# A change to a kernel

A Trainium2 kernel in raw Bass for eight cores. Each change is traced through the code before it is run; then its result is given, and at the end why.

## The inputs

From the reference program:

~~~python
D_MODEL = 1024
BATCH = 8
SEQ = 8192
DEPTH = 1
DEC_BATCH = 32
DEC_SEQ = 2048
PAST_LEN = 128
D_MIX = D_MODEL
D_FOURIER = D_MIX // 4
N_FOURIER_GROUPS = 4
FOURIER_GROUP_DIM = D_FOURIER // N_FOURIER_GROUPS
D_ATTN = D_MIX - D_FOURIER
HEAD_DIM = 64
N_HEADS = D_ATTN // HEAD_DIM
D_PROJ = D_FOURIER + 3 * D_ATTN
D_FF = 2816
WINDOW_DILATIONS = ((128, 1), (512, 4), (2048, 16))
RADIUS = 64
ROPE_THETA = 10000.0
RMS_EPS = 1e-6
MASK_VALUE = -1e30
kernel_name = "hybrid_fnet_dilated_attn_macaron_encoder"
def setup_inputs(seed: int = 0) -> dict:
    key = jax.random.key(seed)
    ks = jax.random.split(key, 20)
    f32 = jnp.float32
    def w(k, shape, fan_in):
        return jax.random.normal(k, shape, f32) * (fan_in ** -0.5)
    def gain(k, shape):
        return 1.0 + 0.02 * jax.random.normal(k, shape, f32)
    return {
        "x_prompt": jax.random.normal(ks[0], (BATCH, SEQ, D_MODEL), f32),
        "x_sample": jax.random.normal(ks[1], (DEC_BATCH, DEC_SEQ, D_MODEL), f32),
        "ffn1_norm": gain(ks[2], (DEPTH, D_MODEL)),
        "ffn1_w_gate": w(ks[3], (DEPTH, D_MODEL, D_FF), D_MODEL),
        "ffn1_w_up": w(ks[4], (DEPTH, D_MODEL, D_FF), D_MODEL),
        "ffn1_w_down": w(ks[5], (DEPTH, D_FF, D_MODEL), D_FF),
        "mix_norm": gain(ks[6], (DEPTH, D_MODEL)),
        "w_in": w(ks[7], (DEPTH, D_MODEL, D_PROJ), D_MODEL),
        "fourier_w": w(ks[8], (DEPTH, N_FOURIER_GROUPS, FOURIER_GROUP_DIM, FOURIER_GROUP_DIM), FOURIER_GROUP_DIM),
        "fourier_out_norm": gain(ks[9], (DEPTH, D_FOURIER)),
        "attn_out_norm": gain(ks[10], (DEPTH, D_ATTN)),
        "w_out": w(ks[11], (DEPTH, D_MIX, D_MODEL), D_MIX),
        "ffn2_norm": gain(ks[12], (DEPTH, D_MODEL)),
        "ffn2_w_gate": w(ks[13], (DEPTH, D_MODEL, D_FF), D_MODEL),
        "ffn2_w_up": w(ks[14], (DEPTH, D_MODEL, D_FF), D_MODEL),
        "ffn2_w_down": w(ks[15], (DEPTH, D_FF, D_MODEL), D_FF),
        "final_norm": gain(ks[16], (D_MODEL,)),
    }
~~~

## The kernel

This version passes the check below. Parts that the changes do not touch are left out, as marked.

~~~python
import contextlib
import math
import numpy as np
import ml_dtypes
import concourse.bass as bass
import concourse.mybir as mybir
from concourse.bass_utils import run_bass_kernel_spmd
F32 = mybir.dt.float32
BF16 = mybir.dt.bfloat16
AF = mybir.ActivationFunctionType
ALU = mybir.AluOpType
D = 1024
DFF = 2816
NF = DFF // 128
T = 512
# ... lines 16 to 26 left out
class Sched:
# ... lines 28 to 31 left out
        self.eng = {}
# ... lines 33 to 42 left out
    def buf(self, name, dram=False):
        self.nbuf += 1
        b = Buf(f"{name}_{self.nbuf}", dram)
        if not dram:
            self.allbufs.append(b)
        return b
    def barrier(self):
        for en in self.eng:
            self.wait_all(en, self.allbufs)
        self.allbufs = [b for b in self.allbufs if b.name.startswith("ps") or b.name.startswith("consts")]
# ... lines 53 to 78 left out
    def op(self, en, fn, reads=(), writes=(), sig=True):
        e = self.eng[en]
        if en != "pe":
            for b in writes:
                assert all(b is not p for p in self.pe_pr), f"write to {b.name} while PE read pending"
                assert all(b is not p for p in self.pe_pw), f"write to {b.name} while PE write pending"
            for b in reads:
                assert all(b is not p for p in self.pe_pw), f"read of {b.name} while PE write pending"
        self._deps(e, reads, writes)
        inst = fn(e["h"])
        if en == "pe" and not sig:
            self.pe_pr.extend(reads)
            self.pe_pw.extend(writes)
            return inst
        e["cnt"] += 1
        inst.then_inc(self.sems[e["sn"]], 1)
        sn, v = e["sn"], e["cnt"]
        rl, wl = list(reads), list(writes)
        if en == "pe":
            rl += self.pe_pr
            wl += self.pe_pw
            self.pe_pr = []
            self.pe_pw = []
        for b in rl:
            b.r[sn] = v
        for b in wl:
            b.w = {sn: v}
            b.r = {}
        return inst
    def dma(self, en, out, in_, sb, reads=(), writes=()):
# ... lines 109 to 114 left out
        if sb.dsem is not None and any(b is sb for b in writes) and sb.dsem in sb.w:
# ... lines 116 to 120 left out
        if sb.dsem is None:
            sb.dsem = "d_" + sb.name
# ... lines 123 to 137 left out
    def wait_all(self, en, bufs):
        e = self.eng[en]
        deps = {}
        for b in bufs:
            for sn, v in list(b.w.items()) + list(b.r.items()):
                if deps.get(sn, 0) < v:
                    deps[sn] = v
        self._emit_waits(e, deps)
# ... lines 146 to 149 left out
    smax = max(seqs)
# ... lines 151 to 164 left out
    for S in sorted(set(seqs)):
        n2 = S // 128
        k1 = np.arange(128)[:, None]
        s2 = np.arange(n2)[None, :]
        tw = 2 * np.pi * (k1 * s2) / float(S)
# ... lines 170 to 174 left out
        w2 = np.zeros((128, n2), np.float32)
# ... lines 176 to 187 left out
    sel = np.zeros((36, 6, 128), np.float32)
# ... lines 189 to 194 left out
class Builder:
    def __init__(self, seqs, consts, phases=(1, 2, 3, 4, 5, 6), debug=False):
        self.seqs = list(seqs)
        self.TOK = sum(seqs)
        self.NT = self.TOK // T
        self.consts = consts
        self.phases = phases
# ... lines 202 to 208 left out
    def dscr(self, name, shape, dt, out=False):
        kind = "ExternalOutput" if (out or self.debug) else "Internal"
        t = self.nc.dram_tensor(name, list(shape), dt, kind=kind).ap()
        self.dram[name] = t
        return t
    def sb(self, st, name, shape, dt):
        return st.enter_context(self.nc.sbuf_tensor(name, list(shape), dt))
    def build(self):
        nc = self.nc
        TOK = self.TOK
# ... lines 219 to 221 left out
        for pre in ("f1", "f2"):
# ... lines 223 to 226 left out
        self.w_out = i_("w_out", [D, D])
        self.fw_pad = i_("fw_pad", [2, 128, 256])
        self.gains = i_("gains", [128, 40])
        cin = {}
        for k, v in self.consts.items():
            cin[k] = i_("c_" + k, v.shape, BF16 if v.dtype == ml_dtypes.bfloat16 else F32)
        self.cin = cin
        self.x1T = self.dscr("x1T", [D, TOK], F32)
        self.qT = self.dscr("qT", [768, TOK], BF16)
        self.kT = self.dscr("kT", [768, TOK], BF16)
        self.vaug = self.dscr("vaug", [6, TOK, 192], BF16)
        self.ab = self.dscr("ab", [TOK, 512], BF16)
# ... lines 239 to 246 stand in the diff
            self.S = S = Sched(nc, es)
            self.B = {n: S.buf(n, dram=True) for n in
                      ("x1T", "qT", "kT", "vaug", "ab", "zs", "fT", "oT", "dens", "rdens", "x2T", "yT")}
            self.g_sb = self.sb(es, "g_sb", [128, 40], F32)
            self.ones = self.sb(es, "ones", [128, 128], BF16)
            self.epsb = self.sb(es, "epsb", [128, 1], F32)
            self.Bc = S.buf("consts")
# ... lines 254 to 256 left out
            pp = [es.enter_context(nc.psum_tensor(f"ps{i}", [128, 2, 512], F32)) for i in range(4)]
            self.pd = pp
            self.ps = [pp[i // 2][:, i % 2, :] for i in range(8)]
            self.Bps = [S.buf(f"ps{i}") for i in range(8)]
            self.Bpd = [S.buf("psd0"), S.buf("psd1")]
            if 1 in self.phases:
                self.ffn_phase("f1", self.xT, None, self.x1T, self.B["x1T"], 0, None)
# ... lines 264 to 274 stand in the diff
            S.wait_all("pool", list(self.B.values()))
        return nc
    def emit_norm(self, xt, xbuf, gc0, out_t, out_buf, sq, sqb, rstd, rstdb, pbank, nchunks=8, c0=0,
                  inv_n=1.0 / 1024, mul_eng=("dve",), oc0=None):
        S = self.S
        pn = self.ps[pbank]
        pb = self.Bps[pbank]
        W = xt.shape[-1]
        for ci in range(nchunks):
# ... lines 284 to 290 left out
        S.op("act", lambda e: e.activation(out=rstd[:, 0:W], in_=pn[:, 0:W], func=AF.Sqrt,
                                           bias=self.epsb[:], scale=inv_n),
             reads=[pb, self.Bc], writes=[rstdb])
        S.op("dve", lambda e: e.reciprocal(out=rstd[:, 0:W], in_=rstd[:, 0:W]), reads=[rstdb], writes=[rstdb])
        for ci in range(nchunks):
            c = c0 + ci
            en = mul_eng[ci % len(mul_eng)]
# ... lines 298 to 302 left out
    def ffn_phase(self, pre, src, srcbuf, dst, dstbuf, gcol, fin_gcol):
        S = self.S
        nc = self.nc
        NT = self.NT
        with contextlib.ExitStack() as st:
# ... lines 308 to 310 left out
            xin = [self.sb(st, pre + f"xin{i}", [128, 8, T], F32) for i in range(2)]
# ... lines 312 to 342 left out
            def load(i):
                S.dma("sp", xin[i % 2][:], srcv[:, :, i * T:(i + 1) * T], Bx[i % 2],
                      reads=([srcbuf] if srcbuf is not None else []), writes=[Bx[i % 2]])
            sq8 = self.sb(st, pre + "sq8", [128, 8, T], BF16)
# ... lines 347 to 381 left out
            def store(i):
                S.dma("sp", dstv[:, :, i * T:(i + 1) * T], xin[i % 2][:], Bx[i % 2],
                      reads=[Bx[i % 2]], writes=[dstbuf])
# ... lines 385 to 424 left out
                def mm(d, f0, f1):
                    py, by = self.ps[(4, 5, 7)[d % 3]], self.Bps[(4, 5, 7)[d % 3]]
                    for f in range(f0, f1):
                        S.op("pe", lambda e, f=f, d=d, py=py: e.matmul(
                            py[:], lhsT=wd[:, hf * 11 + f, d * 128:(d + 1) * 128], rhs=a[:, f, :],
                            start=(f == 0), stop=(f == 10)),
                            reads=[Bwd[pc(hf * 11 + f)], Ba[1 if f == 10 else 0]], writes=[by], sig=(f == 10))
# ... lines 432 to 471 left out
            S.barrier()
    def seq_offsets(self):
        o = 0
        res = []
        for L in self.seqs:
            res.append((o, L))
            o += L
        return res
    def proj_phase(self):
        S = self.S
        NT = self.NT
        cin = self.cin
        with contextlib.ExitStack() as st:
# ... lines 485 to 532 left out
            def load_x(i):
                b = i % 2
                S.dma("sp", xin[b][:], srcv[:, :, i * T:(i + 1) * T], Bx[b], reads=[self.B["x1T"]], writes=[Bx[b]])
# ... lines 536 to 596 left out
            for i in range(NT):
# ... lines 598 to 614 left out
                for c in range(2):
                    bi = (4, 5)[c]
                    for k in range(8):
                        S.op("pe", lambda e, k=k, c=c, bi=bi: e.matmul(
                            self.ps[bi][:], lhsT=win[:, k, c * 128:(c + 1) * 128], rhs=h[:, k, :],
                            start=(k == 0), stop=(k == 7)), reads=[wb(0), Bh], writes=[self.Bps[bi]],
                            sig=(k == 7))
# ... lines 622 to 626 left out
                for tt in range(4):
                    for n, (c0, ncol, hp0, nhp) in enumerate(((0, 512, 0, 4), (512, 256, 4, 2))):
                        bi = (7, 4, 5)[nv % 3]
# ... lines 630 to 643 left out
                for tt in range(4):
                    bi = (6, 7)[tt % 2]
                    pab, bab = self.ps[bi], self.Bps[bi]
                    for c in range(2):
                        S.op("pe", lambda e, c=c, tt=tt, pab=pab: e.matmul(
                            pab[:], lhsT=uT[:, c, tt * 128:(tt + 1) * 128], rhs=mcs[:, c, :],
                            start=(c == 0), stop=(c == 1)), reads=[BuT[c], Bmcs], writes=[bab], sig=(c == 1))
                    S.op("dve", lambda e, tt=tt, pab=pab: e.tensor_copy(out=abo[b][:, tt, :], in_=pab[:]),
                         reads=[bab], writes=[Babo[b]])
                for tt in range(4):
                    S.dma("sp", self.vaug[:, i * T + tt * 128:i * T + (tt + 1) * 128, :].rearrange(
                        "hp p e -> p hp e"), vo[b][:, tt, :, :], Bvo[b], reads=[Bvo[b]], writes=[self.B["vaug"]])
# ... lines 656 to 772 stand in the diff
    def attn_batches(self, L, q0, d):
        QB = 2048
        nqt = L // (128 * d)
        nq = QB // (128 * d)
        t0 = q0 // (128 * d)
        k_lo = max(0, q0 - 1024)
        Lm = L // d
# ... lines 780 to 801 left out
        else:
            for r in range(d):
                for b in range(nq // 2):
# ... lines 805 to 809 left out
                    cb = cell(qa + 2, r, qa + 1, 128)
                    cb.update(s=384, grp=0, o=128, start=False, stop=True)
                    m = 1 if qa == 0 else (2 if qa + 2 == nqt else 0)
                    out.append(dict(cells=[cm, ca, cb], mask=m, evac=[((qa - t0) * 128 * d + r, False)]))
# ... lines 814 to 820 stand in the diff
        nacc = 2
        qs = [self.sb(st, f"p4qs{i}", [128, 2048], BF16) for i in range(2)]
        ks = [self.sb(st, f"p4ks{i}", [128, 4096], BF16) for i in range(2)]
        acc = [self.sb(st, f"p4acc{i}", [128, 2, 2048], F32) for i in range(nacc)]
        vb = [self.sb(st, f"p4vb{i}", [128, 32, 192], BF16) for i in range(2)]
        pt = [self.sb(st, f"p4pt{i}", [128, 2, 512], BF16) for i in range(nslot)]
        mask = self.sb(st, "p4mask", [128, 6, 512], BF16)
        Bk = S.buf("p4c")
# ... lines 829 to 833 left out
        Bpt = [S.buf(f"pt{i}") for i in range(nslot)]
        cnt = dict(b=0, o=0)
        def load_qk(ii):
            o, L, hp, q0 = items[ii]
# ... lines 838 to 843 left out
        def load_v(pi):
            ii, d = divmod(pi, 3)
            d = (1, 4, 16)[d]
            o, L, hp, q0 = items[ii]
# ... lines 848 to 851 left out
            def put(kb, n, m0):
                c0 = (kb - t0) * d * 192
# ... lines 854 to 871 left out
        def stage1(x):
            n = x["n"]
            pst, bst = ps_s[n % len(ps_s)]
            p_, Bp = pt[n % nslot], Bpt[n % nslot]
            ib, d = x["ii"] % 2, x["d"]
            cells = sorted(x["cells"], key=lambda c: c["s"])
            for ci, c in enumerate(cells):
                for X in range(2):
                    hb = 64 * X
                    ksl = ks[ib][hb:hb + 64, c["k"]:c["k"] + 127 * d + 1:d]
                    qsl = qs[ib][hb:hb + 64, c["q"]:c["q"] + (c["n"] - 1) * d + 1:d]
                    S.op("pe", lambda e, X=X, c=c, ksl=ksl, qsl=qsl: e.matmul(
                        pst[:, X, c["s"]:c["s"] + c["n"]], lhsT=ksl, rhs=qsl, start=True, stop=True),
# ... lines 885 to 899 stand in the diff
                for X in range(2):
                    for ci, c in enumerate(cells):
                        S.op("pe", lambda e, X=X, c=c, po=po: e.matmul(
                            po[:, 256 * X + c["o"]:256 * X + c["o"] + c["n"]],
                            lhsT=vt[:, c["v"], 64 * X:64 * X + 128],
                            rhs=p_[:, X, c["s"]:c["s"] + c["n"]], start=c["start"], stop=c["stop"]),
                            reads=[Bv, Bp], writes=[bo], sig=(X == 1 and ci == len(cells) - 1))
                pv = po[:].rearrange("p (x c) -> p x c", x=2)
                if multi:
                    av = acc[ai][:].rearrange("p x (m r) -> p x r m", r=d)[:, :, base:base + 2, :]
                    pv = po[:].rearrange("p (x r m) -> p x r m", x=2, r=2)
                    ba = list(Bacc[ai])
                else:
                    av = acc[ai][:, :, base:base + 255 * d + 1:d]
                    ba = Bacc[ai][base // 512:(base + 255 * d) // 512 + 1]
# ... lines 915 to 917 left out
                else:
                    S.op("dve", lambda e, av=av, pv=pv: e.tensor_tensor(out=av, in0=pv, in1=av, op=ALU.add),
                         reads=[bo] + ba, writes=ba)
        def finish(ii):
            o, L, hp, q0 = items[ii]
            ai = ii % nacc
            a_, ba = acc[ai], Bacc[ai]
            sl = slice(o + q0, o + q0 + 2048)
            for X in range(2):
# ... lines 927 to 933 stand in the diff
            for di, d in enumerate((1, 4, 16)):
                bl = self.attn_batches(L, q0, d)
                for j, x in enumerate(bl):
                    x.update(ii=ii, pi=3 * ii + di, n=len(todo), first=(j == 0), last=(di == 2 and j == len(bl) - 1))
                    todo.append(x)
        load_qk(0)
# ... lines 940 to 1088 stand in the diff
    cols = []
    for v in vecs:
        v = np.asarray(v, np.float32).reshape(-1, 128)
        cols.append(v.T)
    return np.ascontiguousarray(np.concatenate(cols, axis=1))
def prep_shared(inp, seqs):
# ... lines 1095 to 1138 left out
~~~

## The check

Each version is built for the chip and then run in the instruction-level simulator with its race detector on. The run must end, and the outputs must be finite and agree with the reference within bounds. A version can fail by a data race, a semaphore race, a deadlock, NaN or inf, wrong values, a read of memory that it has not written, or a refusal by the build. The simulator fills memory that was never written with NaN and refuses most reads of bytes that still belong to an earlier tile. The race detector takes semaphore waits and drains, with what follows from them, as order. Queue order serves between TensorE's matmuls and transposes, except in the row-tile case below; on another engine it does not order a compute instruction's write after an earlier compute instruction's read, whatever the distance. It also counts as data races, when nothing orders them, two engines on one PSUM bank and 32-partition quadrant, reads included; two matmuls from different row tiles of one tiling mode into one bank and quadrant; and two Pool instructions in which different Q7 cores both read or both write the same 16 partitions, the cores being counted from each operand's start partition. A wait on an engine's compute instruction covers its earlier compute instructions. Most reads of SBUF or PSUM bytes last written under another tensor's name are refused, padding included.

## Change 1, to the kernel above

~~~diff
--- before.py
+++ after.py
@@ -239,8 +239,8 @@
         self.zs = self.dscr("zs", [len(self.seqs), 128, 64, 512], BF16)
         self.fT = self.dscr("fT", [256, TOK], BF16)
         self.oT = self.dscr("oT", [768, TOK], F32)
-        self.dens = self.dscr("dens", [12, TOK], F32)
-        self.rdens = self.dscr("rdens", [36, TOK], BF16)
+        self.dens = self.dscr("dens", [TOK // 2048, 12, 2048], F32)
+        self.rdens = self.dscr("rdens", [TOK // 2048, 36, 2048], BF16)
         self.x2T = self.dscr("x2T", [D, TOK], F32)
         self.yT = self.dscr("yT", [D, TOK], F32, out=True)
         with contextlib.ExitStack() as es:
@@ -264,11 +264,7 @@
             if 2 in self.phases:
                 self.proj_phase()
             if 3 in self.phases:
-                self.fourier_phase()
-            if 4 in self.phases:
-                self.attn_phase()
-            if 5 in self.phases:
-                self.wout_phase()
+                self.mix_phase()
             if 6 in self.phases:
                 self.ffn_phase("f2", self.x2T, self.B["x2T"], self.yT, self.B["yT"], 24, 32)
             S.wait_all("sp", list(self.B.values()))
@@ -656,117 +652,6 @@
                 S.dma("sp", self.ab[sl, :].rearrange("(tt p) e -> p tt e", p=128), abo[b][:], Babo[b],
                       reads=[Babo[b]], writes=[self.B["ab"]])
             S.barrier()
-    def fourier_phase(self):
-        S = self.S
-        cin = self.cin
-        with contextlib.ExitStack() as st:
-            smax = max(self.seqs)
-            ain = [self.sb(st, f"p3ain{i}", [128, 16, 512], BF16) for i in range(2)]
-            zo = [self.sb(st, f"p3zo{i}", [128, 16, 512], BF16) for i in range(2)]
-            zT = [self.sb(st, f"p3zT{i}", [128, 32, 256], BF16) for i in range(2)]
-            fsb = self.sb(st, "p3fsb", [128, 2, smax], BF16)
-            m1 = [self.sb(st, f"p3m{i}", [128, 256], F32) for i in range(4)]
-            w1c = self.sb(st, "p3w1c", [128, 128], BF16)
-            w1ms = self.sb(st, "p3w1ms", [128, 128], BF16)
-            w1mc = self.sb(st, "p3w1mc", [128, 128], BF16)
-            Bk = S.buf("p3c")
-            S.dma("sp", w1c[:], cin["w1c"][:, :], Bk, writes=[Bk])
-            S.dma("sp", w1ms[:], cin["w1ms"][:, :], Bk, writes=[Bk])
-            S.dma("sp", w1mc[:], cin["w1mc"][:, :], Bk, writes=[Bk])
-            tw = {}
-            for L in sorted(set(self.seqs)):
-                n2 = L // 128
-                d_ = {}
-                for nm in ("twc", "tws", "twms"):
-                    d_[nm] = self.sb(st, f"p3{nm}{L}", [128, n2], F32)
-                    S.dma("sp", d_[nm][:], cin[f"{nm}{L}"][:, :], Bk, writes=[Bk])
-                d_["w2"] = self.sb(st, f"p3w2{L}", [128, n2], BF16)
-                S.dma("sp", d_["w2"][:], cin[f"w2_{L}"][:, :], Bk, writes=[Bk])
-                tw[L] = d_
-            Bain = [S.buf("ain0"), S.buf("ain1")]
-            Bzo = [S.buf("zo0"), S.buf("zo1")]
-            BzT = [S.buf("zT0"), S.buf("zT1")]
-            Bf = S.buf("fsb")
-            Bm = [S.buf(f"m{i}") for i in range(4)]
-            fTv = self.fT.rearrange("(c p) t -> p c t", p=128)
-            nch_tot = 0
-            nz = 0
-            mi = 0
-            gi_tot = 0
-            for si, (o, L) in enumerate(self.seq_offsets()):
-                n2 = L // 128
-                d_ = tw[L]
-                abv = self.ab[o:o + L, :].rearrange("(s1 s2) e -> s1 s2 e", s2=n2)
-                for ch in range(n2 // 16):
-                    bb = nch_tot % 2
-                    nch_tot += 1
-                    S.dma("sp", ain[bb][:], abv[:, 16 * ch:16 * ch + 16, :], Bain[bb], reads=[self.B["ab"]],
-                          writes=[Bain[bb]])
-                    for sp_ in range(8):
-                        s2l = 2 * sp_
-                        pre, pim = self.ps[(sp_ % 2) * 2], self.ps[(sp_ % 2) * 2 + 1]
-                        bre, bim = self.Bps[(sp_ % 2) * 2], self.Bps[(sp_ % 2) * 2 + 1]
-                        for j in range(2):
-                            A_ = ain[bb][:, s2l + j, 0:256]
-                            B_ = ain[bb][:, s2l + j, 256:512]
-                            prv = pre[:, j * 256:(j + 1) * 256]
-                            piv = pim[:, j * 256:(j + 1) * 256]
-                            S.op("pe", lambda e, prv=prv, A_=A_: e.matmul(prv, lhsT=w1c[:], rhs=A_, start=True, stop=False),
-                                 reads=[Bain[bb], Bk], writes=[bre], sig=False)
-                            S.op("pe", lambda e, prv=prv, B_=B_: e.matmul(prv, lhsT=w1ms[:], rhs=B_, start=False, stop=True),
-                                 reads=[Bain[bb], Bk], writes=[bre], sig=True)
-                            S.op("pe", lambda e, piv=piv, A_=A_: e.matmul(piv, lhsT=w1ms[:], rhs=A_, start=True, stop=False),
-                                 reads=[Bain[bb], Bk], writes=[bim], sig=False)
-                            S.op("pe", lambda e, piv=piv, B_=B_: e.matmul(piv, lhsT=w1mc[:], rhs=B_, start=False, stop=True),
-                                 reads=[Bain[bb], Bk], writes=[bim], sig=True)
-                        for j in range(2):
-                            s2 = 16 * ch + s2l + j
-                            ma, mb = m1[mi % 4], m1[(mi + 1) % 4]
-                            Bma, Bmb = Bm[mi % 4], Bm[(mi + 1) % 4]
-                            mi += 2
-                            yre = pre[:, j * 256:(j + 1) * 256]
-                            yim = pim[:, j * 256:(j + 1) * 256]
-                            S.op("act", lambda e, ma=ma, yim=yim, s2=s2: e.activation(
-                                out=ma[:], in_=yim, func=AF.Copy, scale=d_["tws"][:, s2:s2 + 1]),
-                                reads=[bim, Bk], writes=[Bma])
-                            S.op("act", lambda e, mb=mb, yim=yim, s2=s2: e.activation(
-                                out=mb[:], in_=yim, func=AF.Copy, scale=d_["twc"][:, s2:s2 + 1]),
-                                reads=[bim, Bk], writes=[Bmb])
-                            S.op("dve", lambda e, ma=ma, yre=yre, s2=s2, j=j: e.scalar_tensor_tensor(
-                                out=zo[bb][:, s2l + j, 0:256], in0=yre, scalar=d_["twc"][:, s2:s2 + 1], in1=ma[:],
-                                op0=ALU.mult, op1=ALU.add), reads=[bre, Bma, Bk], writes=[Bzo[bb]])
-                            S.op("dve", lambda e, mb=mb, yre=yre, s2=s2, j=j: e.scalar_tensor_tensor(
-                                out=zo[bb][:, s2l + j, 256:512], in0=yre, scalar=d_["twms"][:, s2:s2 + 1], in1=mb[:],
-                                op0=ALU.mult, op1=ALU.add), reads=[bre, Bmb, Bk], writes=[Bzo[bb]])
-                    S.dma("sp", self.zs[si, :, 16 * ch:16 * ch + 16, :], zo[bb][:], Bzo[bb], reads=[Bzo[bb]],
-                          writes=[self.B["zs"]])
-                G = 512 // n2
-                fv = fsb[:, :, 0:L].rearrange("p c (k2 k1) -> p c k2 k1", k1=128)
-                for kc in range(4):
-                    zb = nz % 2
-                    nz += 1
-                    for half in range(2):
-                        S.dma("sp", zT[zb][half * n2:(half + 1) * n2, :, :],
-                              self.zs[si, 32 * kc:32 * kc + 32, 0:n2, half * 256:(half + 1) * 256].rearrange(
-                                  "k s e -> s k e"), BzT[zb], reads=[self.B["zs"]], writes=[BzT[zb]])
-                    for ec in range(2):
-                        for g0 in range(0, 32, G):
-                            bi = 4 + gi_tot % 2
-                            gi_tot += 1
-                            pz, bz = self.ps[bi], self.Bps[bi]
-                            for gg in range(G):
-                                k1l = g0 + gg
-                                S.op("pe", lambda e, pz=pz, gg=gg, k1l=k1l, ec=ec, zb=zb: e.matmul(
-                                    pz[:, gg * n2:(gg + 1) * n2], lhsT=zT[zb][0:2 * n2, k1l, ec * 128:(ec + 1) * 128],
-                                    rhs=d_["w2"][0:2 * n2, 0:n2], start=True, stop=True),
-                                    reads=[BzT[zb], Bk], writes=[bz], sig=(gg == G - 1))
-                            k10 = 32 * kc + g0
-                            S.op("dve", lambda e, pz=pz, ec=ec, k10=k10: e.tensor_copy(
-                                out=fv[:, ec, :, k10:k10 + G],
-                                in_=pz[:, 0:G * n2].rearrange("p (g k) -> p k g", k=n2)),
-                                reads=[bz], writes=[Bf])
-                S.dma("sp", fTv[:, :, o:o + L], fsb[:, :, 0:L], Bf, reads=[Bf], writes=[self.B["fT"]])
-            S.barrier()
     def attn_items(self, seqs):
         QB = 2048
         return [(o, L, hp, q0) for (o, L) in seqs for q0 in range(0, L, QB) for hp in range(6)]
@@ -814,7 +699,7 @@
         for x in out:
             x["d"] = d
         return out
-    def attn_stream(self, st, items, ps_s, ps_o, lag):
+    def attn_stream(self, st, items, ps_s, ps_o, lag, done):
         S = self.S
         cin = self.cin
         nslot = lag + 1
@@ -885,15 +770,19 @@
                         reads=[Bq[ib], Bkk[ib]], writes=[bst], sig=(ci == len(cells) - 1 and X == 1))
             S.op("act", lambda e: e.activation(out=p_[:], in_=pst[:], func=AF.Exp, scale=0.125),
                  reads=[bst], writes=[Bp])
+        def stage_mask(x):
+            n = x["n"]
+            p_, Bp = pt[n % nslot], Bpt[n % nslot]
             mk = mask[:, x["mask"], :].unsqueeze(1).to_broadcast([128, 2, 512])
             S.op("dve", lambda e: e.tensor_tensor(out=p_[:], in0=p_[:], in1=mk, op=ALU.mult),
                  reads=[Bp, Bk], writes=[Bp])
-        def stage2(x):
+        def stage2(x, groups):
             n = x["n"]
             p_, Bp = pt[n % nslot], Bpt[n % nslot]
             vt, Bv = vb[x["pi"] % 2], Bvb[x["pi"] % 2]
             ai, d = x["ii"] % nacc, x["d"]
-            for g, (base, multi) in enumerate(x["evac"]):
+            for g in groups:
+                base, multi = x["evac"][g]
                 po, bo = ps_o[cnt["o"] % len(ps_o)]
                 cnt["o"] += 1
                 cells = [c for c in x["cells"] if c["grp"] == g]
@@ -927,7 +816,7 @@
                 S.dma("sp", self.oT[hp * 128 + 64 * X:hp * 128 + 64 * X + 64, sl], a_[64 * X:64 * X + 64, X, :],
                       ba[0], reads=ba, writes=[self.B["oT"]])
                 row = 64 * (1 - X)
-                S.dma("sp", self.dens[2 * hp + X:2 * hp + X + 1, sl], a_[row:row + 1, X, :], ba[0],
+                S.dma("sp", self.dens[(o + q0) // 2048, 2 * hp + X:2 * hp + X + 1, :], a_[row:row + 1, X, :], ba[0],
                       reads=ba, writes=[self.B["dens"]])
         todo = []
         for ii, (o, L, hp, q0) in enumerate(items):
@@ -940,149 +829,325 @@
         load_v(0)
         for n in range(len(todo) + lag):
             if n < len(todo):
-                x = todo[n]
-                stage1(x)
+                stage1(todo[n])
+            yield
+            if n < len(todo):
+                stage_mask(todo[n])
             if n >= lag:
                 y = todo[n - lag]
-                stage2(y)
                 if y["first"]:
                     if y["pi"] + 1 < 3 * len(items):
                         load_v(y["pi"] + 1)
                     if y["pi"] % 3 == 0 and y["ii"] + 1 < len(items):
                         load_qk(y["ii"] + 1)
+                stage2(y, range(len(y["evac"])))
                 if y["last"]:
                     finish(y["ii"])
+                    if items[y["ii"]][2] == 5:
+                        done["n"] += 1
             yield
-    def attn_phase(self):
+    def fourier_stream(self, st, banks):
         S = self.S
-        with contextlib.ExitStack() as st:
-            ps_s = [(self.pd[i], S.buf(f"pss{i}")) for i in range(3)]
-            ps_o = [(self.ps[6 + i], self.Bps[6 + i]) for i in range(2)]
-            for _ in self.attn_stream(st, self.attn_items(self.seq_offsets()), ps_s, ps_o, 2):
-                pass
-            S.barrier()
-    def wout_phase(self):
+        cin = self.cin
+        CH = 8
+        smax = max(self.seqs)
+        ain = [self.sb(st, f"p3ain{i}", [128, CH, 512], BF16) for i in range(2)]
+        zo = [self.sb(st, f"p3zo{i}", [128, CH, 512], BF16) for i in range(2)]
+        zT = [self.sb(st, f"p3zT{i}", [128, 16, 256], BF16) for i in range(2)]
+        fsb = self.sb(st, "p3fsb", [128, 2, smax], BF16)
+        m1 = [self.sb(st, f"p3m{i}", [128, 256], F32) for i in range(4)]
+        w1c = self.sb(st, "p3w1c", [128, 128], BF16)
+        w1ms = self.sb(st, "p3w1ms", [128, 128], BF16)
+        w1mc = self.sb(st, "p3w1mc", [128, 128], BF16)
+        Bk = S.buf("p3c")
+        bufs = [Bk]
+        def nb(name):
+            bufs.append(S.buf(name))
+            return bufs[-1]
+        S.dma("sp", w1c[:], cin["w1c"][:, :], Bk, writes=[Bk])
+        S.dma("sp", w1ms[:], cin["w1ms"][:, :], Bk, writes=[Bk])
+        S.dma("sp", w1mc[:], cin["w1mc"][:, :], Bk, writes=[Bk])
+        tw = {}
+        for L in sorted(set(self.seqs)):
+            n2 = L // 128
+            d_ = {}
+            for nm in ("twc", "tws", "twms"):
+                d_[nm] = self.sb(st, f"p3{nm}{L}", [128, n2], F32)
+                S.dma("sp", d_[nm][:], cin[f"{nm}{L}"][:, :], Bk, writes=[Bk])
+            d_["w2"] = self.sb(st, f"p3w2{L}", [128, n2], BF16)
+            S.dma("sp", d_["w2"][:], cin[f"w2_{L}"][:, :], Bk, writes=[Bk])
+            tw[L] = d_
+        Bain = [nb("ain0"), nb("ain1")]
+        Bzo = [nb("zo0"), nb("zo1")]
+        BzT = [nb("zT0"), nb("zT1")]
+        Bf = nb("fsb")
+        Bm = [nb(f"m{i}") for i in range(4)]
+        fTv = self.fT.rearrange("(c p) t -> p c t", p=128)
+        seqs = list(enumerate(self.seq_offsets()))
+        chunks = [(si, o, L, ch) for si, (o, L) in seqs for ch in range(L // 128 // CH)]
+        mi = 0
+        def load_a(n):
+            si, o, L, ch = chunks[n]
+            abv = self.ab[o:o + L, :].rearrange("(s1 s2) e -> s1 s2 e", s2=L // 128)
+            S.dma("sp", ain[n % 2][:], abv[:, CH * ch:CH * ch + CH, :], Bain[n % 2], reads=[self.B["ab"]],
+                  writes=[Bain[n % 2]])
+        load_a(0)
+        load_a(1)
+        yield
+        for n, (si, o, L, ch) in enumerate(chunks):
+            bb = n % 2
+            d_ = tw[L]
+            for s2l in range(CH):
+                bi = banks[s2l % 2]
+                pz, bz = self.ps[bi], self.Bps[bi]
+                A_, B_ = ain[bb][:, s2l, 0:256], ain[bb][:, s2l, 256:512]
+                for half, (wa, wb_) in enumerate(((w1c, w1ms), (w1ms, w1mc))):
+                    ov = pz[:, half * 256:(half + 1) * 256]
+                    S.op("pe", lambda e, ov=ov, wa=wa, A_=A_: e.matmul(ov, lhsT=wa[:], rhs=A_, start=True, stop=False),
+                         reads=[Bain[bb], Bk], writes=[bz], sig=False)
+                    S.op("pe", lambda e, ov=ov, wb_=wb_, B_=B_: e.matmul(ov, lhsT=wb_[:], rhs=B_, start=False, stop=True),
+                         reads=[Bain[bb], Bk], writes=[bz], sig=(half == 1))
+                s2 = CH * ch + s2l
+                ma, mb = m1[mi % 4], m1[(mi + 1) % 4]
+                Bma, Bmb = Bm[mi % 4], Bm[(mi + 1) % 4]
+                mi += 2
+                yre, yim = pz[:, 0:256], pz[:, 256:512]
+                S.op("act", lambda e, ma=ma, yim=yim, s2=s2, d_=d_: e.activation(
+                    out=ma[:], in_=yim, func=AF.Copy, scale=d_["tws"][:, s2:s2 + 1]),
+                    reads=[bz, Bk], writes=[Bma])
+                S.op("act", lambda e, mb=mb, yim=yim, s2=s2, d_=d_: e.activation(
+                    out=mb[:], in_=yim, func=AF.Copy, scale=d_["twc"][:, s2:s2 + 1]),
+                    reads=[bz, Bk], writes=[Bmb])
+                S.op("dve", lambda e, ma=ma, yre=yre, s2=s2, s2l=s2l, bb=bb, d_=d_: e.scalar_tensor_tensor(
+                    out=zo[bb][:, s2l, 0:256], in0=yre, scalar=d_["twc"][:, s2:s2 + 1], in1=ma[:],
+                    op0=ALU.mult, op1=ALU.add), reads=[bz, Bma, Bk], writes=[Bzo[bb]])
+                S.op("dve", lambda e, mb=mb, yre=yre, s2=s2, s2l=s2l, bb=bb, d_=d_: e.scalar_tensor_tensor(
+                    out=zo[bb][:, s2l, 256:512], in0=yre, scalar=d_["twms"][:, s2:s2 + 1], in1=mb[:],
+                    op0=ALU.mult, op1=ALU.add), reads=[bz, Bmb, Bk], writes=[Bzo[bb]])
+                yield
+            S.dma("sp", self.zs[si, :, CH * ch:CH * ch + CH, :], zo[bb][:], Bzo[bb], reads=[Bzo[bb]],
+                  writes=[self.B["zs"]])
+            if n + 2 < len(chunks):
+                load_a(n + 2)
+        second = [(si, o, L, kc) for si, (o, L) in seqs for kc in range(8)]
+        def load_z(n):
+            si, o, L, kc = second[n]
+            n2 = L // 128
+            for half in range(2):
+                S.dma("sp", zT[n % 2][half * n2:(half + 1) * n2, :, :],
+                      self.zs[si, 16 * kc:16 * kc + 16, 0:n2, half * 256:(half + 1) * 256].rearrange(
+                          "k s e -> s k e"), BzT[n % 2], reads=[self.B["zs"]], writes=[BzT[n % 2]])
+        load_z(0)
+        load_z(1)
+        for _ in range(6):
+            yield
+        gt = 0
+        for n, (si, o, L, kc) in enumerate(second):
+            n2 = L // 128
+            d_ = tw[L]
+            zb = n % 2
+            G = min(512 // n2, 16)
+            fv = fsb[:, :, 0:L].rearrange("p c (k2 k1) -> p c k2 k1", k1=128)
+            for ec in range(2):
+                for g0 in range(0, 16, G):
+                    bi = banks[gt % 2]
+                    gt += 1
+                    pz, bz = self.ps[bi], self.Bps[bi]
+                    for gg in range(G):
+                        k1l = g0 + gg
+                        S.op("pe", lambda e, pz=pz, gg=gg, k1l=k1l, ec=ec, zb=zb, n2=n2, d_=d_: e.matmul(
+                            pz[:, gg * n2:(gg + 1) * n2], lhsT=zT[zb][0:2 * n2, k1l, ec * 128:(ec + 1) * 128],
+                            rhs=d_["w2"][0:2 * n2, 0:n2], start=True, stop=True),
+                            reads=[BzT[zb], Bk], writes=[bz], sig=(gg == G - 1))
+                    k10 = 16 * kc + g0
+                    S.op("dve", lambda e, pz=pz, ec=ec, k10=k10, G=G, n2=n2, fv=fv: e.tensor_copy(
+                        out=fv[:, ec, :, k10:k10 + G],
+                        in_=pz[:, 0:G * n2].rearrange("p (g k) -> p k g", k=n2)),
+                        reads=[bz], writes=[Bf])
+                    yield
+            if n + 2 < len(second):
+                load_z(n + 2)
+            if kc == 7:
+                S.dma("sp", fTv[:, :, o:o + L], fsb[:, :, 0:L], Bf, reads=[Bf], writes=[self.B["fT"]])
+        for en in S.eng:
+            S.wait_all(en, bufs)
+    def wout_stream(self, st, done, banks):
         S = self.S
         NT = self.NT
         cin = self.cin
-        with contextlib.ExitStack() as st:
-            wo = self.sb(st, "p5wo", [128, 8, D], BF16)
-            xin = [self.sb(st, f"p5xin{i}", [128, 8, T], F32) for i in range(3)]
-            mf = [self.sb(st, f"p5mf{i}", [128, 2, T], BF16) for i in range(3)]
-            ma = [self.sb(st, f"p5ma{i}", [128, 6, T], F32) for i in range(3)]
-            rdt = [self.sb(st, f"p5rd{i}", [36, T], BF16) for i in range(3)]
-            mixs = [self.sb(st, f"p5mix{i}", [128, 8, T], BF16) for i in range(2)]
-            sq8 = [self.sb(st, f"p5sq8{i}", [128, 8, T], BF16) for i in range(2)]
-            rstd = [self.sb(st, f"p5rstd{i}", [128, T], F32) for i in range(2)]
-            sel = self.sb(st, "p5sel", [36, 6, 128], BF16)
-            Bwo, Bsel = S.buf("wo"), S.buf("sel")
-            Bx = [S.buf(f"x{i}") for i in range(3)]
-            Bmf = [S.buf(f"mf{i}") for i in range(3)]
-            Bma = [[S.buf(f"ma{i}{c}") for c in range(6)] for i in range(3)]
-            Brd = [S.buf(f"rd{i}") for i in range(3)]
-            Bmixs = [S.buf("mix0"), S.buf("mix1")]
-            Bsq8 = [[S.buf(f"sq8{i}{c}") for c in range(8)] for i in range(2)]
-            Brs = [S.buf("rs0"), S.buf("rs1")]
-            wov = self.w_out.rearrange("(k p) f -> p k f", p=128)
-            for k in range(0, 8, 2):
-                S.dma("pool", wo[:, k:k + 2, :], wov[:, k:k + 2, :], Bwo, writes=[Bwo])
-            S.dma("sp", sel[:], cin["sel"].rearrange("r (c m) -> r c m", c=6), Bsel, writes=[Bsel])
-            nd = self.TOK // 8
-            dn = self.sb(st, "p5dn", [96, nd], F32)
-            d3 = [self.sb(st, f"p5d3{i}", [96, nd], BF16) for i in range(3)]
-            Bdn = S.buf("dn")
-            Bd3 = [S.buf(f"d3{i}") for i in range(3)]
-            S.dma("sp", dn[:], self.dens.rearrange("h (a f) -> (h a) f", f=nd), Bdn, reads=[self.B["dens"]],
+        wo = self.sb(st, "p5wo", [128, 8, D], BF16)
+        xin = [self.sb(st, f"p5xin{i}", [128, 8, T], F32) for i in range(2)]
+        mf = [self.sb(st, f"p5mf{i}", [128, 2, T], BF16) for i in range(2)]
+        ma = [self.sb(st, f"p5ma{i}", [128, 6, T], F32) for i in range(2)]
+        rdt = [self.sb(st, f"p5rd{i}", [36, T], BF16) for i in range(2)]
+        mixs = [self.sb(st, f"p5mix{i}", [128, 8, T], BF16) for i in range(2)]
+        sq8 = self.sb(st, "p5sq8", [128, 8, T], BF16)
+        rstd = [self.sb(st, f"p5rstd{i}", [128, T], F32) for i in range(2)]
+        sel = self.sb(st, "p5sel", [36, 6, 128], BF16)
+        dn = self.sb(st, "p5dn", [96, 256], F32)
+        d3 = [self.sb(st, f"p5d3{i}", [96, 256], BF16) for i in range(3)]
+        Bwo, Bsel = S.buf("wo"), S.buf("sel")
+        Bx = [S.buf(f"x{i}") for i in range(2)]
+        Bmf = [S.buf(f"mf{i}") for i in range(2)]
+        Bma = [[S.buf(f"ma{i}{c}") for c in range(6)] for i in range(2)]
+        Brd = [S.buf(f"rd{i}") for i in range(2)]
+        Bmixs = [S.buf("mix0"), S.buf("mix1")]
+        Bsq8 = [S.buf(f"sq8{c}") for c in range(8)]
+        Brs = [S.buf("rs0"), S.buf("rs1")]
+        Bdn = S.buf("dn")
+        Bd3 = [S.buf(f"d3{i}") for i in range(3)]
+        wov = self.w_out.rearrange("(k p) f -> p k f", p=128)
+        for k in range(0, 8, 2):
+            S.dma("pool", wo[:, k:k + 2, :], wov[:, k:k + 2, :], Bwo, writes=[Bwo])
+        S.dma("sp", sel[:], cin["sel"].rearrange("r (c m) -> r c m", c=6), Bsel, writes=[Bsel])
+        x1v, fv, ov, x2v = [x.rearrange("(c p) t -> p c t", p=128) for x in (self.x1T, self.fT, self.oT, self.x2T)]
+        ring = dict(i=0)
+        def bank():
+            b = banks[ring["i"] % len(banks)]
+            ring["i"] += 1
+            return self.ps[b], self.Bps[b]
+        def dens_a(bk):
+            S.dma("sp", dn[:], self.dens[bk].rearrange("h (a f) -> (h a) f", f=256), Bdn, reads=[self.B["dens"]],
                   writes=[Bdn])
+        def dens_b(bk):
             S.op("dve", lambda e: e.reciprocal(out=dn[:], in_=dn[:]), reads=[Bdn], writes=[Bdn])
             for i in range(3):
                 S.op("dve", lambda e, i=i: e.tensor_copy(out=d3[i][:], in_=dn[:]), reads=[Bdn], writes=[Bd3[i]])
                 if i < 2:
                     S.op("dve", lambda e, i=i: e.tensor_tensor(out=dn[:], in0=dn[:], in1=d3[i][:], op=ALU.subtract),
                          reads=[Bdn, Bd3[i]], writes=[Bdn])
-                S.dma("sp", self.rdens[12 * i:12 * i + 12, :].rearrange("h (a f) -> (h a) f", f=nd), d3[i][:], Bd3[i],
-                      reads=[Bd3[i]], writes=[self.B["rdens"]])
-            x1v = self.x1T.rearrange("(c p) t -> p c t", p=128)
-            fv = self.fT.rearrange("(c p) t -> p c t", p=128)
-            ov = self.oT.rearrange("(c p) t -> p c t", p=128)
-            x2v = self.x2T.rearrange("(c p) t -> p c t", p=128)
-            def load(i):
-                b = i % 3
-                sl = slice(i * T, (i + 1) * T)
-                S.dma("sp", rdt[b][:], self.rdens[:, sl], Brd[b], reads=[self.B["rdens"]], writes=[Brd[b]])
-                S.dma("sp", ma[b][:], ov[:, :, sl], Bma[b][0], reads=[self.B["oT"]], writes=Bma[b])
-                S.dma("sp", mf[b][:], fv[:, :, sl], Bmf[b], reads=[self.B["fT"]], writes=[Bmf[b]])
-                S.dma("sp", xin[b][:], x1v[:, :, sl], Bx[b], reads=[self.B["x1T"]], writes=[Bx[b]])
-            def bcast(i, c):
-                b = i % 3
-                pn, pb = self.ps[4 + c % 2], self.Bps[4 + c % 2]
-                S.op("pe", lambda e: e.matmul(pn[:], lhsT=sel[:, c, :], rhs=rdt[b][:], start=True, stop=True),
-                     reads=[Bsel, Brd[b]], writes=[pb])
-                S.op("dve", lambda e: e.tensor_tensor(out=ma[b][:, c, :], in0=pn[:], in1=ma[b][:, c, :], op=ALU.mult),
-                     reads=[pb, Bma[b][c]], writes=[Bma[b][c]])
-                S.op("act", lambda e: e.activation(out=sq8[i % 2][:, 2 + c, :], in_=ma[b][:, c, :], func=AF.Square),
-                     reads=[Bma[b][c]], writes=[Bsq8[i % 2][2 + c]])
-            def sq_f(i):
-                b = i % 3
-                for c in range(2):
-                    S.op("act", lambda e, c=c: e.activation(out=sq8[i % 2][:, c, :], in_=mf[b][:, c, :], func=AF.Square),
-                         reads=[Bmf[b]], writes=[Bsq8[i % 2][c]])
-            def N(i):
-                for g, (c0, nck, inv_n) in enumerate(((0, 2, 1.0 / 256), (2, 6, 1.0 / 768))):
-                    pn, pb = self.ps[6 + g], self.Bps[6 + g]
-                    for ci in range(nck):
-                        c = c0 + ci
-                        S.op("pe", lambda e, c=c, ci=ci, nck=nck, pn=pn, i=i: e.matmul(
-                            pn[:], lhsT=self.ones[:], rhs=sq8[i % 2][:, c, :], start=(ci == 0), stop=(ci == nck - 1)),
-                            reads=[Bsq8[i % 2][c], self.Bc], writes=[pb], sig=(ci == nck - 1))
-                    S.op("act", lambda e, pn=pn, g=g, inv_n=inv_n: e.activation(
-                        out=rstd[g][:], in_=pn[:], func=AF.Ln, bias=self.epsb[:], scale=inv_n),
-                        reads=[pb, self.Bc], writes=[Brs[g]])
-                    S.op("act", lambda e, g=g: e.activation(out=rstd[g][:], in_=rstd[g][:], func=AF.Exp, scale=-0.5),
-                         reads=[Brs[g]], writes=[Brs[g]])
-            def M(i, c):
-                b = i % 3
-                ap, bf = (mf[b][:, c, :], Bmf[b]) if c < 2 else (ma[b][:, c - 2, :], Bma[b][c - 2])
-                g = 0 if c < 2 else 1
-                S.op("dve", lambda e, c=c, ap=ap, g=g, i=i: e.scalar_tensor_tensor(
-                    out=mixs[i % 2][:, c, :], in0=ap, scalar=self.g_sb[:, 16 + c:16 + c + 1], in1=rstd[g][:],
-                    op0=ALU.mult, op1=ALU.mult), reads=[bf, Brs[g], self.Bc], writes=[Bmixs[i % 2]])
-            def mm(i, dch):
-                b = i % 3
-                py, by = self.ps[dch % 4], self.Bps[dch % 4]
-                for k in range(8):
-                    S.op("pe", lambda e, k=k, dch=dch, py=py: e.matmul(
-                        py[:], lhsT=wo[:, k, dch * 128:(dch + 1) * 128], rhs=mixs[i % 2][:, k, :],
-                        start=(k == 0), stop=(k == 7)), reads=[Bwo, Bmixs[i % 2]], writes=[by], sig=(k == 7))
-                S.op("dve", lambda e, dch=dch, py=py: e.tensor_tensor(
-                    out=xin[b][:, dch, :], in0=py[:], in1=xin[b][:, dch, :], op=ALU.add),
-                    reads=[by, Bx[b]], writes=[Bx[b]])
-            def store(i):
-                b = i % 3
-                S.dma("act", x2v[:, :, i * T:(i + 1) * T], xin[b][:], Bx[b], reads=[Bx[b]], writes=[self.B["x2T"]])
-            for j in range(min(2, NT)):
-                load(j)
-            for j in range(min(2, NT)):
-                sq_f(j)
-                for c in range(6):
-                    bcast(j, c)
-            N(0)
-            for c in range(8):
-                M(0, c)
-            for i in range(NT):
-                if i + 2 < NT:
-                    load(i + 2)
+                S.dma("sp", self.rdens[bk, 12 * i:12 * i + 12, :].rearrange("h (a f) -> (h a) f", f=256), d3[i][:],
+                      Bd3[i], reads=[Bd3[i]], writes=[self.B["rdens"]])
+        def load_m(i):
+            b, bk, j = i % 2, i // 4, i % 4
+            sl = slice(i * T, (i + 1) * T)
+            S.dma("sp", ma[b][:], ov[:, :, sl], Bma[b][0], reads=[self.B["oT"]], writes=Bma[b])
+            S.dma("sp", mf[b][:], fv[:, :, sl], Bmf[b], reads=[self.B["fT"]], writes=[Bmf[b]])
+            S.dma("sp", rdt[b][:], self.rdens[bk, :, j * T:(j + 1) * T], Brd[b], reads=[self.B["rdens"]],
+                  writes=[Brd[b]])
+        def load_x(i):
+            b = i % 2
+            S.dma("sp", xin[b][:], x1v[:, :, i * T:(i + 1) * T], Bx[b], reads=[self.B["x1T"]], writes=[Bx[b]])
+        def bcast(i, c):
+            b = i % 2
+            pn, pb = bank()
+            S.op("pe", lambda e: e.matmul(pn[:], lhsT=sel[:, c, :], rhs=rdt[b][:], start=True, stop=True),
+                 reads=[Bsel, Brd[b]], writes=[pb])
+            S.op("dve", lambda e: e.tensor_tensor(out=ma[b][:, c, :], in0=pn[:], in1=ma[b][:, c, :], op=ALU.mult),
+                 reads=[pb, Bma[b][c]], writes=[Bma[b][c]])
+            S.op("act", lambda e: e.activation(out=sq8[:, 2 + c, :], in_=ma[b][:, c, :], func=AF.Square),
+                 reads=[Bma[b][c]], writes=[Bsq8[2 + c]])
+        def sq_f(i):
+            b = i % 2
+            for c in range(2):
+                S.op("act", lambda e, c=c: e.activation(out=sq8[:, c, :], in_=mf[b][:, c, :], func=AF.Square),
+                     reads=[Bmf[b]], writes=[Bsq8[c]])
+        def N(i, g):
+            c0, nck, inv_n = ((0, 2, 1.0 / 256), (2, 6, 1.0 / 768))[g]
+            pn, pb = bank()
+            for ci in range(nck):
+                c = c0 + ci
+                S.op("pe", lambda e, c=c, ci=ci: e.matmul(
+                    pn[:], lhsT=self.ones[:], rhs=sq8[:, c, :], start=(ci == 0), stop=(ci == nck - 1)),
+                    reads=[Bsq8[c], self.Bc], writes=[pb], sig=(ci == nck - 1))
+            S.op("act", lambda e: e.activation(out=rstd[g][:], in_=pn[:], func=AF.Ln, bias=self.epsb[:], scale=inv_n),
+                 reads=[pb, self.Bc], writes=[Brs[g]])
+            S.op("act", lambda e: e.activation(out=rstd[g][:], in_=rstd[g][:], func=AF.Exp, scale=-0.5),
+                 reads=[Brs[g]], writes=[Brs[g]])
+        def M(i, c):
+            b = i % 2
+            ap, bf = (mf[b][:, c, :], Bmf[b]) if c < 2 else (ma[b][:, c - 2, :], Bma[b][c - 2])
+            g = 0 if c < 2 else 1
+            S.op("dve", lambda e: e.scalar_tensor_tensor(
+                out=mixs[b][:, c, :], in0=ap, scalar=self.g_sb[:, 16 + c:16 + c + 1], in1=rstd[g][:],
+                op0=ALU.mult, op1=ALU.mult), reads=[bf, Brs[g], self.Bc], writes=[Bmixs[b]])
+        def mm(i, dch):
+            b = i % 2
+            py, by = bank()
+            for k in range(8):
+                S.op("pe", lambda e, k=k: e.matmul(
+                    py[:], lhsT=wo[:, k, dch * 128:(dch + 1) * 128], rhs=mixs[b][:, k, :],
+                    start=(k == 0), stop=(k == 7)), reads=[Bwo, Bmixs[b]], writes=[by], sig=(k == 7))
+            S.op("dve", lambda e: e.tensor_tensor(
+                out=xin[b][:, dch, :], in0=py[:], in1=xin[b][:, dch, :], op=ALU.add),
+                reads=[by, Bx[b]], writes=[Bx[b]])
+        def store(i):
+            b = i % 2
+            S.dma("sp", x2v[:, :, i * T:(i + 1) * T], xin[b][:], Bx[b], reads=[Bx[b]], writes=[self.B["x2T"]])
+        def fetch(i):
+            if i >= NT:
+                return
+            bk = i // 4
+            while done["n"] <= bk:
+                yield False
+            if i % 4 == 0:
+                dens_a(bk)
+                for _ in range(3):
+                    yield True
+                dens_b(bk)
+                for _ in range(3):
+                    yield True
+            load_m(i)
+        def prep(i):
+            sq_f(i)
+            for c in range(6):
+                bcast(i, c)
+                if c % 2 == 1:
+                    yield True
+            for g in range(2):
+                N(i, g)
+            yield True
+        load_x(0)
+        load_x(1)
+        yield from fetch(0)
+        yield from fetch(1)
+        for _ in range(3):
+            yield True
+        yield from prep(0)
+        for c in range(8):
+            M(0, c)
+        for i in range(NT):
+            yield from fetch(i + 2)
+            if i + 1 < NT:
+                yield from prep(i + 1)
+            for dch in range(8):
+                mm(i, dch)
                 if i + 1 < NT:
-                    N(i + 1)
-                for dch in range(8):
-                    mm(i, dch)
-                    if i + 1 < NT:
-                        M(i + 1, dch)
-                store(i)
-                if i + 2 < NT:
-                    sq_f(i + 2)
-                    for c in range(6):
-                        bcast(i + 2, c)
+                    M(i + 1, dch)
+                yield True
+            store(i)
+            if i + 2 < NT:
+                load_x(i + 2)
+    def mix_phase(self):
+        S = self.S
+        with contextlib.ExitStack() as st:
+            items = self.attn_items(self.seq_offsets())
+            steps = sum(len(self.attn_batches(L, q0, d)) for (o, L, hp, q0) in items for d in (1, 4, 16))
+            done = dict(n=0)
+            ps_s = [(self.pd[i], S.buf(f"pss{i}")) for i in range(2)]
+            ps_o = [(self.ps[4 + i], self.Bps[4 + i]) for i in range(2)]
+            A = self.attn_stream(st, items, ps_s, ps_o, 2, done)
+            next(A)
+            fs = contextlib.ExitStack()
+            F = self.fourier_stream(fs, (6, 7))
+            W = None
+            k = 0
+            credit = 0.0
+            rate = 20.0 * self.NT / (2.0 * steps * 0.8)
+            for _ in A:
+                k += 1
+                if W is None:
+                    if k % 2 == 0 and next(F, "end") == "end":
+                        fs.close()
+                        W = self.wout_stream(st, done, (6, 7))
+                else:
+                    credit = min(credit + rate, 4.0)
+                    while credit >= 1.0:
+                        credit -= 1.0
+                        if not next(W, False):
+                            break
+            for _ in W:
+                pass
             S.barrier()
 SEQS = (8192, 2048, 2048, 2048, 2048)
 def _gain_cols(*vecs):
~~~

### Trace

1. Hunks in order.
- `dens` becomes [TOK/2048,12,2048] and `rdens` becomes [TOK/2048,36,2048].
- `build` calls `mix_phase` in place of phases 3, 4 and 5.
- `fourier_phase` and its closing barrier are removed.
- `attn_stream` gains `done`.
- The mask multiply moves into `stage_mask`; `stage2` takes `groups`.
- `finish` writes `dens[(o+q0)//2048, ...]`.
- The attention loop gets a second yield; `load_v` and `load_qk` move before `stage2`; `done["n"]` counts items with hp==5.
- New `fourier_stream`: CH=8, banks 6 and 7, `yre` and `yim` as two halves of one bank, tensors on the stack `fs`.
- New `wout_stream`: double buffers, one `sq8`, a bank ring over 6 and 7, generators `fetch` and `prep`.
- `mix_phase` interleaves the streams: `ps_s` = pd0, pd1 (banks 0 to 3), `ps_o` = banks 4 and 5.

2. Fourier first stage, PE side. For n=0, s2l=0: `bi = banks[0]` = 6. Half 0 writes columns 0:256 with start=True, then start=False. Half 1 does the same on 256:512. The second start clears the written-bits of the whole bank, but group 0 is complete by then and only bits are cleared, so `yre` keeps its data. Only the fourth matmul signals (`sig=(half == 1)`), and `op` then sets `bz.w` to that PE count. The values are correct here.

3. Readers of bank 6 for s2l=0, in emission order:
- ACT1: `in_=yim`, `reads=[bz, Bk], writes=[Bma]` (m0).
- ACT2: `in_=yim`, `reads=[bz, Bk], writes=[Bmb]` (m1).
- DVE1: `in0=yre`, `reads=[bz, Bma, Bk]`.
- DVE2: `in0=yre`, `reads=[bz, Bmb, Bk]`.

`yre, yim = pz[:, 0:256], pz[:, 256:512]` puts both operands in bank 6 on all 128 partitions, so all four quadrants are touched. In the removed code `pre` and `pim` were separate banks, (0,1) or (2,3): ACT read only `bim` and DVE only `bre`.

4. Is DVE1 ordered against ACT2? DVE1 waits for the writer of `bz` (PE), of `Bma` (ACT1) and of `Bk` (the constant DMAs). Its write of `Bzo[0]` has no earlier access on the first trip. Nothing names ACT2's count. Call ACT1's count v, so ACT2's is v+1; DVE1 waits only for v, and a wait covers earlier instructions, not later ones. The other direction fails too: ACT2 is emitted before DVE1 and cannot wait for it.

The body of `_deps` is left out. The printed `op` records a read only as `b.r[sn] = v`, and both instructions list `bz` under `reads`, so no printed line orders one read of `bz` after another.

The Trainium skill, "PSUM — Partial Sum Buffer", states that a ScalarE read and a VectorE read on one bank and quadrant collide even at disjoint columns. The check counts that pair as a data race. DVE2 waits on `Bmb` and is therefore behind both ACT reads, which leaves ACT2 against DVE1 as the open pair.

5. When is it met? `next(A)` runs first. At k=2 Fourier issues its constants plus `load_a(0)` and `load_a(1)`, then yields. At k=4 it emits s2l=0 of chunk 0. Between ACT1 and DVE2 there is no yield, so no attention instruction falls in between and adds a wait on the ACT semaphore. Earlier DVE waits on ACT (`stage_mask` on the Exp) cover counts below v. The pair repeats on bank 7 for s2l=1 (m2, m3), and so on through 16 chunks × 8 = 128 steps, to s2l=7 of chunk 15 on bank 7.

6. Attention banks. `ps_s` has two entries while `nslot` = 3. `stage1(n+2)` writes `pss[n%2]`, which is tracked as read by the Exp of n. The Exp is the only reader of `pst`, and DVE is the only reader of `po` in the printed lines; lines 915 to 917 are left out. Banks 0 to 5 are disjoint from 6 and 7. The `pt` slot n%3 is rewritten by `stage1(n+3)` in iteration n+3, after `stage2(n)` in iteration n+2, and `Bpt` carries that dependency.

7. Moved `load_v(pi+1)`. It writes `vb[(pi+1)%2]`, last read by the batches of pi−1, whose `stage2` calls are all emitted before y (the first of pi) comes up. `load_qk(ii+1)` writes slot (ii+1)%2, and `stage1` of item ii−1 was emitted well before. Emission order is sound in both cases.

8. PE pending asserts. No yield in the three streams falls inside a matmul group, and the last member of each group signals (`half == 1`, `gg == G - 1`, `ci == nck - 1`, `k == 7`, last cell, or the default `sig=True`). `pe_pr` and `pe_pw` are therefore empty when another stream emits.

9. Fourier second stage. For L=8192: n2=64, G=min(8,16)=8, 512 columns, and `zT` partitions 0:128. For L=2048: n2=16, G=16, 256 columns, partitions 0:32. kc 0..7 × 16 covers k1 0..127. For L=2048 `zs` is written at s2 0:16 (two chunks) and read at `0:n2`. Only PE and DVE touch the bank here, through `bz`. A matmul with K=32 starts at partition 0, so it is one row tile.

10. SBUF lifetime. Attention tensors are entered on `st` at `next(A)`, Fourier tensors on `fs` above them, and `fs.close()` precedes the allocations of W, so the stack order holds. The closing `S.wait_all(en, bufs)` orders the reuse.
- Attention per partition: qs 8, ks 16, acc 32, vb 24, pt 6, mask 6 = 92 KiB.
- Fourier: 16+16+16+32+4+about 2 = 86 KiB, total 178 KiB.
- Wout: wo 16, xin 32, mf 4, ma 24, rdt 2, mixs 16, sq8 8, rstd 4, sel 1.5, dn 1, d3 1.5 = 110 KiB, total 202 KiB plus under 1 KiB of constants.

The limit is about 208 KiB. In bytes: 94208 + 112640 + 420 = 207268 against about 212,800, a margin of about 5,500 bytes.

11. Does W start while A runs? Fourier needs 1+128+6+(8×4+32×2=96)+1 = 232 calls, so k=464. A yields twice per batch. There are 48 items, with 8 batches each for d=4 by `range(d)` × `nq // 2`, so d=4 alone gives 768 yields. `W` is not None at `for _ in W`.

12. Wout order. `fetch(2)` runs `load_m(2)` into slot 0 after `prep(0)` and `M(0,·)`. `fetch(3)` at i=1 writes slot 1 after `M(1,·)` from i=0. `fetch(4)` waits for done>1, and items run in block order, so the `dens[1]` writes are emitted first. The ring alternates banks 6 and 7. `bcast` and `mm` banks are read by DVE alone and `N` banks by ACT alone, and the next PE write waits on the tracked reader. How DRAM buffers record several writers lies in `dma`, which is left out.

13. Weighing. The build-time items close: space fits and the asserts hold. The unordered ACT2 read of `yim` and DVE1 read of `yre` on bank 6 arises from emission order alone, so it is present on every schedule. It comes at k=4 of the mixed phase, before any wout work. The forecast is a PSUM bank conflict reported as a data race.

Verdict before the run: it fails with a data race (chance of passing: 7 in 100).

### Result

The version failed with a data race.

~~~text
PsumBankConflict: PSUM bank conflict (core 0): DVE READ(ps3) and the earlier Activation READ(ps3) both use PSUM bank 6, partitions 0-31, and nothing orders them: the earlier instruction is Activation instruction #1929 and engine DVE is only synchronized with Activation instructions through #1928.
Prior Instruction I-40067 : ACT Activation out=[dt.float32@p3m1_set:[[256, 128], [1, 256]]] in=[dt.float32@ps3_set+256:[[1024, 128], [1, 256]], 0, dt.float32@p3twc8192_set:[[64, 128], [1, 1]], 0] func=ActivationFunctionType.Copy  update:S[s_act]++1
Current Instruction I-40071 : DVE TensorScalarPtr out=[dt.bfloat16@p3zo0_set:[[4096, 128], [1, 256]]] in=[dt.float32@ps3_set:[[1024, 128], [1, 256]], dt.float32@p3twc8192_set:[[64, 128], [1, 1]], dt.float32@p3m0_set:[[256, 128], [1, 256]]] op0=AluOpType.mult reverse0=False op1=AluOpType.add reverse1=False apply_transpose=False is_tensor_scalar_addr=False is_scalar_tensor_tensor=True is_tensor_tensor_scan=False negate_second_output=False  update:S[s_dve]++1
~~~

## Trying a fix

Step 4 of the trace found this. Activation #1929 is ACT2, reading `yim` at `ps3_set+256` for the `twc` scale. The DVE instruction is DVE1, reading `yre`; its wait on `Bma` reaches only #1928, ACT1. DVE1 must also wait for ACT2, the writer of `Bmb`.

~~~diff
--- before.py
+++ after.py
@@ -921,5 +921,5 @@
                 S.op("dve", lambda e, ma=ma, yre=yre, s2=s2, s2l=s2l, bb=bb, d_=d_: e.scalar_tensor_tensor(
                     out=zo[bb][:, s2l, 0:256], in0=yre, scalar=d_["twc"][:, s2:s2 + 1], in1=ma[:],
-                    op0=ALU.mult, op1=ALU.add), reads=[bz, Bma, Bk], writes=[Bzo[bb]])
+                    op0=ALU.mult, op1=ALU.add), reads=[bz, Bma, Bmb, Bk], writes=[Bzo[bb]])
                 S.op("dve", lambda e, mb=mb, yre=yre, s2=s2, s2l=s2l, bb=bb, d_=d_: e.scalar_tensor_tensor(
                     out=zo[bb][:, s2l, 256:512], in0=yre, scalar=d_["twms"][:, s2:s2 + 1], in1=mb[:],
~~~

Naming `Bmb` makes DVE1 wait for ACT2, so both ScalarE reads precede both VectorE reads on banks 6 and 7. The next matmul there waits for both engines through `bz`, and no cycle arises because ACT2 is emitted first. No space is added. The remaining risk is a later fault the early stop hid, in the DRAM tracking of `dens` and `rdens` or the tensor reuse after `fs.close()`; the printed order looks sound. Chance of passing: 82 in 100.

The patched version passed the check.

The run confirms that the added wait on `Bmb` orders ACT2 before DVE1, and that no fault behind it trips the check; it was not run on a chip. This cures the fault and keeps the change whole. DVE1 can no longer overlap ACT2, which one shared bank requires. That the next matmul waits for both engines through `bz` rested on the left-out `_deps`. The printed code shows no second place to mend.

## Why change 1 failed

Two engines that access one PSUM bank and quadrant at the same time collide, read against read and disjoint columns included, as the Trainium skill, "PSUM — Partial Sum Buffer", states; the check reports such a pair when nothing orders it. The old `fourier_phase` had the same four reader ops and waits; the separate banks `pre` and `pim` protected them. By that page a chip raises `PSUM_COLLISION` (status 1004) when such reads overlap, and the readers mostly get wrong data.

The trace in hindsight. Steps 3 and 4 decided it, and both hold.

The figures of step 10 recount: 94208 + 112640 + 420 = 207268, which leaves about 5,500 of about 212,800 bytes; whether the builder pads is not printed.

Step 4 rested on the left-out `_deps`; the message settles that reads are not ordered against reads. Steps 6 and 12 rested on left-out lines (one evacuation branch, `dma`); the patched version keeps that code unchanged and passes, which settles them for the simulator only.

To carry over. When a change merges two PSUM outputs into one bank of a raw Bass kernel, list every access to that bank and check that each pair from two different engines on one 32-partition quadrant is ordered by waits or drains, directly or through a chain; a tracker that orders reads only after writes leaves read against read open, even at disjoint columns.
